# A change to a kernel

A Trainium2 kernel in raw Bass. Each change is traced through the code before it is run; then its result is given, and at the end why.

## The inputs

From the reference program:

~~~python
D_MODEL = 1024
BATCH = 1
SEQ = 512
DEPTH = 1
EPS = 1e-6
POOL_WINDOWS = (2, 4, 8, 16)
POOL_GROUPS = 4
POOL_WIDTH = D_MODEL // 2
POOL_GROUP_DIM = POOL_WIDTH // POOL_GROUPS
DN_HEADS = 8
DN_HEAD_DIM = 128
DN_WIDTH = DN_HEADS * DN_HEAD_DIM
CONV_WIDTH = 4
CHUNK = 64
PEER_HEADS = 8
N_KEYS = 128
N_EXPERTS = N_KEYS * N_KEYS
PEER_TOPK = 16
PEER_HALF = 128
PEER_QUERY_DIM = 2 * PEER_HALF
PEER_BLOCK = 64
SPLIT_POINTS = (
    POOL_WIDTH,
    POOL_WIDTH + 3 * DN_WIDTH,
    POOL_WIDTH + 4 * DN_WIDTH,
    POOL_WIDTH + 4 * DN_WIDTH + DN_HEADS,
    POOL_WIDTH + 4 * DN_WIDTH + 2 * DN_HEADS,
    POOL_WIDTH + 4 * DN_WIDTH + 2 * DN_HEADS + D_MODEL,
)
IN_COLS = POOL_WIDTH + 4 * DN_WIDTH + 2 * DN_HEADS + 2 * D_MODEL
SSD_HEADS = 16
SSD_HEAD_DIM = 64
SSD_INNER = SSD_HEADS * SSD_HEAD_DIM
SSD_GROUPS = 2
SSD_STATE = 128
SSD_CONV = 4
SSD_SCAN_CHUNK = CHUNK
CONV_DIM = SSD_INNER + 2 * SSD_GROUPS * SSD_STATE
SB_HEADS = 16
SB_HEAD_DIM = 64
SB_BLOCK = 128
def setup_inputs(seed=0):
    out = dict(first_inputs(seed))
    for name, value in second_inputs(seed + 1).items():
        if name != "x":
            out[name + "_2"] = value
    return out
def setup_inputs(seed=0):
    import zlib
    import numpy as np
    out = dict(_drawn_inputs(seed))
    spreads = {}
    factors = {'b_gate_2': 8.0, 'conv_b_2': 3.309}
    for name, (base, spread) in spreads.items():
        noise = np.random.default_rng([zlib.crc32(name.encode()), seed]).standard_normal(out[name].shape)
        drawn = base * np.exp(spread * noise) if base else spread * noise
        out[name] = __import__('jax').numpy.asarray(drawn.astype(out[name].dtype))
    for name, factor in factors.items():
        out[name] = (out[name] * factor).astype(out[name].dtype)
    return out
~~~

## The kernel

This version passes the check below. Parts that the changes do not touch are left out, as marked.

~~~python
from contextlib import ExitStack, contextmanager
import numpy as np
import concourse.bass as bass
from concourse import mybir
ALU = mybir.AluOpType
ACT = mybir.ActivationFunctionType
AX = mybir.AxisListType
F32 = mybir.dt.float32
F32R = mybir.dt.float32r
U32 = mybir.dt.uint32
P = 128
D = 1024
S = 512
# ... lines 14 to 22 left out
N_KEYS = 128
# ... lines 24 to 49 left out
MISC, RAW_AT, SPLIT_AT, X_AT, R = 0, 6, 14, 22, 38
# ... lines 51 to 59 left out
    def at(self, name, page, shape, dt=F32):
        self.names += 1
        assert page + int(np.prod(shape[1:])) * 4 / PAGE <= N_PAGES, (name, page, shape)
        return self.nc.alloc_sbuf_tensor_at(f"{name}_{self.names}", list(shape), dt,
                                            offset=SBUF_FROM + int(page * PAGE))
    def const(self, name, shape, dt=F32):
        at = self.consts_end
# ... lines 67 to 76 left out
        before = self.nc.snapshot_sems()
# ... lines 78 to 82 left out
        at = COLS[name][0] + i
# ... lines 84 to 150 left out
class TokenNorm:
# ... lines 152 to 165 left out
        self.scaled, self.turned, self.columned, self.high, self.low, self.small_used, self.small_loaded = (
            g.sem(x) for x in ("scaled", "turned", "columned", "x_high", "x_low", "small_used", "small_loaded"))
# ... lines 168 to 198 left out
    def scale_by_scalar(self, act, t):
# ... lines 200 to 203 left out
        act.activation(self.rows[:, t % 2, :], self.g.h[:, t, :], ACT.Copy,
                       scale=self.rs[:, r, t:t + 1]).then_inc(self.scaled, 1)
    def scale(self, dve, t):
# ... lines 207 to 233 left out
    def split_columns(self, act, t):
        for half in range(2):
            k = 2 * t + half
            act.wait_ge(self.columned, k + 1)
            act.activation(self.g.xh[:, TT * half:TT * half + TT, t * P:t * P + P], self.col[:, k % 2, :, :],
                           ACT.Copy).then_inc(self.high, 1)
    def columns(self, dve, t, weight, lows=True):
        g = self.g
        for half in range(2):
            k = 2 * t + half
            dve.wait_ge(self.turned, k + 1)
# ... lines 245 to 357 left out
def constants(g):
# ... lines 359 to 374 left out
    g.first_gates = g.sem("first_gates")
# ... lines 376 to 380 left out
def delta_front(g, act_buf, rows_ps):
# ... lines 382 to 421 left out
    read, summed, done, cleared, silu, squared, rows_summed = (g.sem(x) for x in (
        "bank_read", "conv_step", "conv_out", "pad_cleared", "silu_done", "squared", "rows_summed"))
    soft, rows_cleared, turned, tail, last_spread, rate_made, root, rows_high, rows_low, mask_made = (
# ... lines 425 to 443 left out
    with ExitStack() as stack:
# ... lines 445 to 448 left out
        first, second, third = (b1, b4), (b2, b5), (b3, b6)
# ... lines 450 to 458 left out
        with nc.Block() as block:
# ... lines 460 to 470 left out
            def _(pe):
# ... lines 472 to 547 left out
                def product(h, lv):
# ... lines 549 to 606 left out
                for j in range(N_CONV):
                    pe.wait_ge(g.low_split, base + j + 1)
                    if j >= 4:
                        pe.wait_ge(read, j - 3)
                    mm_columns(g, pe, base + j, tiles_in[j % 4][:, :]).then_inc(g.tile_used, 1)
                    if j == 3:
                        pe.wait_ge(soft, 11)
                        for c in range(TT):
                            pe.transpose(cols_ps[:, c * P:c * P + 64], rows[0:64, c * P:c * P + P], g.ident[0:64, 0:64])\
                              .then_inc(turned, 1)
# ... lines 617 to 625 left out
                pe.wait_ge(read, N_CONV - 1)
                spreads(0)
                fill(0, 0, 4)
                pe.wait_ge(read, N_CONV)
# ... lines 630 to 694 left out
            def _(act):
# ... lines 696 to 713 left out
                def grow(h):
                    act.wait_ge(m["diffed"], h + 1)
                    act.activation(per(bufs[h % 2]["qg"]), first[h % 2][:, :], ACT.Exp).then_inc(m["grown"], 1)
# ... lines 717 to 729 left out
                for j in range(N_CONV):
                    split_high(g, act, 0, j + 2)
                    if j == 0:
                        act.activation(neg_a[0:8, :], g.heads[0:8, 0:1], ACT.Exp).then_inc(rate_made, 1)
                        act.wait_ge(soft, 1)
                        act.activation(t[0:8, :], v[0:8, :], ACT.Abs).then_inc(soft, 1)
                        act.wait_ge(soft, 2)
                        act.activation(t[0:8, :], t[0:8, :], ACT.Exp, scale=-1.0).then_inc(soft, 1)
                        act.wait_ge(soft, 3)
                        act.activation(t[0:8, :], t[0:8, :], ACT.Ln, bias=1.0).then_inc(soft, 1)
# ... lines 740 to 754 left out
                    act.activation(pre[:, j % 2, 3:], tiles_in[j % 4][:, :], ACT.Copy).then_inc(read, 1)
# ... lines 756 to 762 left out
                    if j == 21:
                        act.wait_ge(root, 8)
                        act.activation(rows_h[:, :], rows[:, :], ACT.Copy).then_inc(rows_high, 1)
                finish(N_CONV - 1)
                for k in range(HEADS // 2):
# ... lines 768 to 776 left out
                    for lv in range(1, LEVELS):
                        for s in range(2):
                            b = bufs[s]
                            act.wait_ge(m["crossed"], at_level(h + s, lv - 1, LEVELS - 1))
                            act.activation(per(b["x"]), second[s][:, :], ACT.Copy).then_inc(m["cross_read"], 1)
                        if lv < LEVELS - 1:
                            for s in range(2):
                                b = bufs[s]
                                act.wait_ge(m["inv_turned"], at_level(h + s, lv - 1, LEVELS - 2))
                                act.activation(per(b["inv"]), third[s][:, :], ACT.Copy).then_inc(m["inv_made"], 1)
# ... lines 787 to 795 left out
                    for s in range(2):
                        act.wait_ge(m["w_made"], h + s + 1)
                        act.activation(per(bufs[s]["w"]), second[s][:, :], ACT.Copy).then_inc(m["w_read"], 1)
# ... lines 799 to 803 left out
                    for s in range(2):
                        act.wait_ge(m["out_made"], at_level(h + s, TT - 1, TT))
                        if k == 3:
                            act.wait_ge(o_summed, h + s - 1)
                            act.activation(sq[:, s, :], second[s][:, :], ACT.Square).then_inc(o_squared, 1)
                        act.activation(act_buf[:, Q + h + s, :], second[s][:, :], ACT.Copy).then_inc(m["head_done"], 1)
# ... lines 810 to 812 left out
                for q in range(n_windows):
                    act.wait_ge(pool_scaled, q + 1)
                    act.activation(g.ph[:, q, :], pool_y[:, q, :], ACT.Copy).then_inc(p_high, 1)
                evict(N_FILL + 1)
                for h in range(HEADS):
                    act.wait_ge(y_made, h + 1)
                    act.activation(g.yh[:, h, :], y[:, h % 3, :], ACT.Copy).then_inc(y_high, 1)
# ... lines 820 to 822 left out
            def _(pool):
                steps_done = 0
                def did(ins):
                    nonlocal steps_done
                    ins.then_inc(window_step, 1)
# ... lines 828 to 898 left out
            def _(dve):
# ... lines 900 to 904 left out
                for j in range(N_CONV):
# ... lines 906 to 926 left out
                    if j == 4:
                        dve.wait_ge(turned, TT)
# ... lines 929 to 947 left out
                    dve.wait_ge(read, j + 1)
                    for k in range(TAPS):
                        tap = g.cols[:, w + k:w + k + 1]
                        if k == 0:
                            if j >= 2:
                                dve.wait_ge(silu, j - 1)
                            ins = dve.tensor_scalar(mixed[:, b, :], pre[:, b, 0:S], tap, None, ALU.mult)
                        else:
                            dve.wait_ge(summed, 3 * j + k)
                            ins = dve.scalar_tensor_tensor(out=mixed[:, b, :], in0=pre[:, b, k:k + S], scalar=tap,
                                                           in1=mixed[:, b, :], op0=ALU.mult, op1=ALU.add)
                        ins.then_inc(summed if k < 3 else done, 1)
                dve.wait_ge(silu, N_CONV)
                ident = g.ident[:, :].unsqueeze(1).to_broadcast([P, TT, P])
                for k in range(HEADS // 2):
                    h0 = 2 * k
                    tiles = fillers(k)
                    for h in (h0, h0 + 1):
                        b, s = bufs[h % 2], h % 2
                        dve.wait_ge(m["sum_spread"], h + 1)
                        for c in range(TT):
                            ins = dve.tensor_scalar(b["dec"][:, c, :], chunks(first[s])[:, c, :], sum_c[:, h, c:c + 1],
                                                    0.0, ALU.subtract, ALU.min)
                        ins.then_inc(m["diffed"], 1)
# ... lines 972 to 979 left out
                    for h in (h0, h0 + 1):
# ... lines 981 to 983 left out
                        dve.tensor_tensor(per(b["db"]), per(b["dec"]), first[s][:, :], ALU.mult).then_inc(m["betad"], 1)
                        dve.wait_ge(m["grams"], h + 1)
                        dve.wait_ge(m["betad"], h + 1)
                        dve.tensor_tensor(per(b["d"]), second[s][:, :], per(b["db"]), ALU.mult).then_inc(m["lowered"], 1)
# ... lines 988 to 1020 left out
                    for c in range(TT - 1):
                        for h in (h0, h0 + 1):
                            b, s = bufs[h % 2], h % 2
                            dve.wait_ge(m["state_made"], at_level(h, c, TT - 1))
                            if c == 0:
                                dve.tensor_copy(b["st"][:, :], chunks(first[s])[:, c, :]).then_inc(m["state_added"], 1)
# ... lines 1027 to 1062 left out
def merge(g, a, a_chunks, b, rows_from, ready, page, bias=None):
# ... lines 1064 to 1066 left out
    gate = g.at("gate", R + 52, [P, 2, S])
# ... lines 1068 to 1080 left out
    with ExitStack() as stack:
        banks = g.banks(stack, 4, "merge")
        with nc.Block() as block:
# ... lines 1084 to 1100 left out
            def _(act):
                for p, (n, kind) in enumerate(tiles):
                    split_high(g, act, 0, p + 2)
                    if is_gate(kind):
# ... lines 1105 to 1107 left out
                        b_col = g.col(bias, n + DC * (kind // 2)) if bias else 0.0
                        act.activation(gate[:, kind // 2, :], banks[p % 4][:, :], ACT.Sigmoid,
                                       bias=b_col).then_inc(gated, 1)
                    if kind == IN_B:
                        act.wait_ge(both, n + 1)
                        act.activation(g.mh[:, n, :], m[:, 2, :], ACT.Copy).then_inc(high, 1)
            @block.vector
            def _(dve):
                for p, (n, kind) in enumerate(tiles):
# ... lines 1117 to 1122 left out
                    else:
                        by = gate[:, j, :]
# ... lines 1125 to 1133 left out
def mm_rows(pe, hi, lo, bank, xh, xl, half, start, stop):
    w = slice(half * 512, half * 512 + 512)
# ... lines 1136 to 1143 left out
def out_split_high(g, act, slots, c):
    t = g.base + c
    act.wait_ge(g.raw_loaded[t % RAW], 16 * (t // RAW + 1))
    act.activation(slots.high[c], g.raw[:, t % RAW, :], ACT.Copy).then_inc(g.high_split, 1)
# ... lines 1148 to 1152 left out
def out_bank(g, pe, slots, q, bank, done):
    w = slice(q // 2 * P, q // 2 * P + P)
# ... lines 1155 to 1165 left out
def mix_out_norm(g, weight, keys_page):
    nc, base = g.nc, g.base
    slots = OutSlots(g, (R + 20, R + 24, R + 28, R + 32, R + 36, R + 40))
    g.keys = g.at("keys", keys_page, [P, 2 * HEADS, N_KEYS])
    done, added, keys_loaded = g.sem("out_done"), g.sem("rows_added"), g.sem("keys_loaded")
    with ExitStack() as stack:
        out = g.banks(stack, 3, "out")
        norm = TokenNorm(g, R + 44, stack, 4)
        with nc.Block() as block:
# ... lines 1175 to 1202 left out
            def _(dve):
                for c in range(2, N_OUT):
                    out_split_low(g, dve, slots, c)
                for t in range(TT):
# ... lines 1207 to 1211 left out
                    norm.scale(dve, t)
# ... lines 1213 to 1218 left out
def mix_out_finish(g):
# ... lines 1220 to 1226 left out
    done, loaded, summed, root, scaled, added, stored = (g.sem(x) for x in (
        "out_done", "post_loaded", "summed", "root", "scaled", "added", "stored"))
    with ExitStack() as stack:
        out = g.banks(stack, 2 * TT, "out")
        with nc.Block() as block:
            @block.sync
            def _(sp):
                sp.dma_start(wp[:, :], g.io["norm_post"]).then_inc(loaded, 16)
                stream_load_each(g, sp, N_OUT)
                for q in range(2 * TT):
                    rows, w = slice(q // 2 * P, q // 2 * P + P), slice(q % 2 * 512, q % 2 * 512 + 512)
                    sp.wait_ge(added, q + 1)
                    sp.dma_start(g.io["out"][rows, w], res[:, q // 2, w]).then_inc(stored, 16)
                sp.wait_ge(stored, 16 * 2 * TT)
# ... lines 1241 to 1260 left out
            def _(dve):
# ... lines 1262 to 1264 left out
                for t in range(TT):
# ... lines 1266 to 1276 left out
                    for q in (2 * t, 2 * t + 1):
                        w = slice(q % 2 * 512, q % 2 * 512 + 512)
                        dve.scalar_tensor_tensor(out=res[:, t, w], in0=out[q][:, :], scalar=rs, in1=wp[:, w],
                                                 op0=ALU.mult, op1=ALU.mult).then_inc(scaled, 1)
                    for q in (2 * t, 2 * t + 1):
                        w = slice(q % 2 * 512, q % 2 * 512 + 512)
# ... lines 1283 to 1285 left out
def past(eng, sem, count, passed):
    eng.wait_ge(sem, count)
    eng.sem_inc(passed, 1)
def top16(dve, n, values, work, best, at, picked, passed, count, meanwhile=None):
# ... lines 1290 to 1293 left out
    past(dve, picked, count + n, passed)
# ... lines 1295 to 1298 left out
    past(dve, picked, count + 2 * n, passed)
    for r in range(n):
        dve.max(best[:, r, 8:16], work(r)).then_inc(picked, 1)
    past(dve, picked, count + 4 * n, passed)
    for r in range(n):
        dve.max_index(at[:, r, 8:16], best[:, r, 8:16], work(r)).then_inc(picked, 1)
    return count + 5 * n
N_CAND = 80
QUAD = 4
GROUP = 32
QUADS = S // QUAD
# ... lines 1310 to 1316 stand in the diff
def tiles_done():
    done, chunk = {}, FIRST_DOWN * DC
    for t in range(TT):
        for _ in range(AT_ONCE[t]):
            chunk += DC
            done.setdefault(-1 - t, []).append(chunk // DC - 1)
        for q in range(PER_TILE):
            for _ in range(spread_chunks(t, q)):
                chunk += 1
                if chunk % DC == 0:
                    done.setdefault(t * PER_TILE + q, []).append(chunk // DC - 1)
    return done, chunk // DC
def peer_route(g):
# ... lines 1330 to 1333 left out
    score = g.at("score", R + 6, [P, 2, TT, N_KEYS])
    key_work = g.at("key_work", R + 40, [P, TT, N_KEYS])
    key_best = g.at("key_best", R + 44, [P, 2, TT, TOPK])
    key_where = g.at("key_where", R + 45, [P, 2, TT, TOPK], U32)
    stage = [g.at("stage0", R, [P, N_KEYS, GROUP]), g.at("stage1", H_AT, [P, N_KEYS, GROUP])]
    g.gate = g.at("gate", R, [P, S // GROUP, 4, GROUP])
# ... lines 1340 to 1342 left out
    first = g.at("first", R + 36, [P, S])
    gate = g.at("gate", R + 37, [P, S])
    second = g.at("second", R + 38, [P, S])
    count = g.at("count", R + 39, [P, N_KEYS])
# ... lines 1347 to 1349 left out
    hot2 = g.at("hot2", R + 40, [P, 4, QUAD, N_KEYS])
    hot1 = g.at("hot1", R + 44, [P, 4, QUAD, N_KEYS])
    cand = g.at("cand", R + 48, [P, HEADS, N_CAND])
    work = g.at("work", R + 49.25, [P, HEADS, N_CAND])
    best = g.at("best", R + 50.5, [P, HEADS, TOPK])
    where = g.at("where", R + 50.75, [P, HEADS, TOPK], U32)
    part = g.at("part", R + 51, [P, 2, hk], U32)
# ... lines 1357 to 1375 stand in the diff
        return v.rearrange("p (h k) -> p h k", k=TOPK)
    with ExitStack() as stack:
        qb = g.banks(stack, 4, "query")
        sb = g.banks(stack, 4, "score")
        down, bank = qb[0:3], qb[3]
        with nc.Block() as block:
            @block.sync
# ... lines 1383 to 1392 stand in the diff
                def score_tile(j):
                    pe.wait_ge(q_read, j + 1)
                    if j >= 4:
                        pe.wait_ge(s_read, j - 3)
                    for t in range(TT):
                        last = pe.matmul(sb[j % 4][:, t * P:t * P + P], query[:, j % 2, t * P:t * P + P],
                                         keys[:, j, :], start=True, stop=True)
                    last.then_inc(scored, 1)
                for j in range(N_QUERY):
                    pe.wait_ge(g.low_split, base + j + 1)
                    mm_columns(g, pe, base + j, qb[j % 4][:, :], stop=FIRST)
                    if j:
                        score_tile(j - 1)
                    mm_columns(g, pe, base + j, qb[j % 4][:, :], start=FIRST).then_inc(g.tile_used, 1)
                score_tile(N_QUERY - 1)
                chunk = 0
                def down_chunk():
# ... lines 1410 to 1412 left out
                    if c == 0:
                        pe.wait_ge(g.low_split, base + N_QUERY + j + 1)
                        pe.wait_ge(activated, j + 1)
# ... lines 1416 to 1418 left out
                def turn(t):
                    pe.wait_ge(chosen_made, TOPK * (t + 1) + 1)
                    pe.wait_ge(step, steps_of * (t + 1))
                    if t:
                        pe.wait_ge(kept, 3 * t)
                    for k in range(2):
                        for r in range(TOPK):
                            pe.matmul(bank[:, k * P:k * P + P], chosen[:, r, k * hk:k * hk + hk], ident_r[:, :],
                                      start=(r == 0), stop=(r == TOPK - 1), skip_group_check=True)
                    pe.transpose(bank[:, 2 * P:3 * P], res[:, :], g.ident[:, :]).then_inc(turned, 1)
# ... lines 1429 to 1435 stand in the diff
                        ins = pe.matmul(sb[n % 4][:, k * P:k * P + P], hot2[:, n % 4, k, :], hot1[:, n % 4, k, :],
                                        start=True, stop=True)
                    ins.then_inc(product, 1)
                for _ in range(FIRST_DOWN * DC):
                    down_chunk()
                for t in range(TT):
# ... lines 1442 to 1444 left out
                    for q in range(PER_TILE):
                        multiply(t * PER_TILE + q)
                        for _ in range(spread_chunks(t, q)):
                            down_chunk()
                for _ in range((EARLY - n_spread) * DC):
                    down_chunk()
            @block.scalar
            def _(act):
                for j in range(N_QUERY):
# ... lines 1454 to 1457 left out
                    act.activation(query[:, j % 2, :], qb[j % 4][:, :], ACT.Copy).then_inc(q_read, 1)
# ... lines 1459 to 1461 left out
                    act.activation(score[:, j % 2, :, :].rearrange("p t k -> p (t k)"), sb[j % 4][:, :],
                                   ACT.Copy).then_inc(s_read, 1)
                def down_done(j):
                    split_high(g, act, 0, N_QUERY + j + 2)
                    tile_done(g, act, 0, N_QUERY + j)
                    act.activation(g.early[:, j, :], down[j % 3][:, :], ACT.Gelu).then_inc(activated, 1)
# ... lines 1468 to 1481 stand in the diff
                    if j == 3:
                        grow(0)
                act.wait_ge(h_saved, 16)
                for t in range(TT):
                    act.wait_ge(kept, 3 * t + 3)
# ... lines 1487 to 1492 stand in the diff
                        last_row(t * PER_TILE + q)
                    for j in done_at.get(-1 - t, ()):
                        down_done(j)
                    for q in range(PER_TILE):
                        n = t * PER_TILE + q
                        grp, at = divmod(n, per_group)
                        past(act, product, n + 1, act_passed)
                        if q + 4 < PER_TILE:
                            distance(n + 4)
                        if at == 0 and grp >= 2:
                            act.wait_ge(stored[grp % 2], 16 * (grp // 2))
                        act.activation(stage[grp % 2][:, :, at * QUAD:at * QUAD + QUAD],
                                       sb[n % 4][:, :].rearrange("p (t e) -> p e t", e=N_KEYS),
                                       ACT.Copy).then_inc(read, 1)
                        if q + 4 < PER_TILE:
                            last_row(n + 4)
                        if at == per_group - 1:
                            act.wait_ge(read, n + 1)
                            act.dma_start(g.gates[grp], stage[grp % 2][:, :, :]).then_inc(stored[grp % 2], 16)
                        for j in done_at.get(n - 1, ()):
                            if q:
                                down_done(j)
                        if q == 24 and t + 1 < TT:
                            grow(t + 1)
                    for j in done_at.get(t * PER_TILE + PER_TILE - 1, ()):
# ... lines 1518 to 1523 stand in the diff
                          allow_small_or_imprecise_dtypes=True).then_inc(counted, 1)
                for j in range(N_QUERY):
                    split_low(g, pool, 0, j + 2)
                    past(pool, key_picked, per_half * (j + 1), pool_passed)
                    for to, src, at in ((vals, key_best, j), (keyno, key_where, j % 2 * HEADS + j // 2)):
                        pool.tensor_copy(to[:, :, at, :], src[:, j % 2, :, :]).then_inc(key_kept, 1)
                def low(j):
                    split_low(g, pool, 0, N_QUERY + j + 2)
                def rows(n):
# ... lines 1533 to 1543 stand in the diff
                for t in range(TT):
                    pool.wait_ge(kept, 3 * t + 3)
                    for q in range(PER_TILE):
                        n = t * PER_TILE + q
                        if q == 4:
                            for j in done_at.get(-1 - t, ()):
                                low(j)
# ... lines 1551 to 1554 left out
                    for q in range(PER_TILE - 6, PER_TILE):
                        for j in done_at.get(t * PER_TILE + q, ()):
                            low(j)
                for j in range(n_spread, EARLY):
                    low(j)
            @block.vector
            def _(dve):
# ... lines 1562 to 1569 left out
                dve.tensor_copy(ident_r[:, :], g.ident[:, :]).then_inc(chosen_made, 1)
                dve.wait_ge(key_kept, 2 * N_QUERY)
                made = 0
                def rows(upto):
                    nonlocal made
                    if made >= upto * PER_TILE:
                        return
                    n = made
# ... lines 1578 to 1591 stand in the diff
                    for r, out in enumerate((first, second, gate)):
                        dve.tensor_copy(out[:, t * P:t * P + P], bank[:, r * P:r * P + P]).then_inc(kept, 1)
                    dve.wait_ge(kept, 3 * t + 3)
                def pick(t):
                    v1, v2 = vals[:, t, 0::2, :], vals[:, t, 1::2, :]
                    dve.tensor_tensor(cand[:, :, 0:TOPK], v1[:, :, 0:1].to_broadcast([P, HEADS, TOPK]), v2,
                                      ALU.add).then_inc(summed, 1)
                    dve.tensor_tensor(cand[:, :, TOPK:TOPK + 56].rearrange("p h (a b) -> p h a b", b=8),
                                      v1[:, :, 1:8].unsqueeze(3).to_broadcast([P, HEADS, 7, 8]),
                                      v2[:, :, 0:8].unsqueeze(2).to_broadcast([P, HEADS, 7, 8]),
                                      ALU.add).then_inc(summed, 1)
                    dve.tensor_tensor(cand[:, :, TOPK + 56:], v1[:, :, 8:TOPK],
                                      v2[:, :, 0:1].to_broadcast([P, HEADS, 8]), ALU.add).then_inc(summed, 1)
# ... lines 1605 to 1632 left out
                    dve.tensor_tensor(heads(res[:, :]), best[:, :, :], best[:, :, 0:1].to_broadcast([P, HEADS, TOPK]),
# ... lines 1634 to 1642 left out
                    dve.scalar_tensor_tensor(out=tail_b[:, :], in0=partf[:, 0, :], scalar=9.0, in1=partf[:, 1, :],
                                             op0=ALU.is_equal, op1=ALU.mult).then_inc(step, 1)
                    dve.tensor_scalar(eight[:, :], partf[:, 0, :], 1.0, 8.0, ALU.is_equal, ALU.mult).then_inc(step, 1)
# ... lines 1646 to 1654 left out
                    for r in range(TOPK):
                        dve.scalar_tensor_tensor(
                            out=chosen[:, r, :].rearrange("p (j k) -> p j k", k=TOPK),
                            in0=ranks[:, :, :].rearrange("p a (h k) -> p (a h) k", k=TOPK), scalar=float(r),
                            in1=keyno[:, t, :, r].unsqueeze(2).to_broadcast([P, n_halves, TOPK]),
                            op0=ALU.is_equal, op1=ALU.mult).then_inc(chosen_made, 1)
# ... lines 1661 to 1667 left out
                    dve.tensor_tensor(heads(res[:, :]), heads(res[:, :]),
                                      total[:, 1, :].unsqueeze(2).to_broadcast([P, HEADS, TOPK]),
                                      ALU.mult).then_inc(step, 1)
                for t in range(TT):
                    pick(t)
                    while made < t * PER_TILE:
# ... lines 1674 to 1679 left out
    before = n - n_banks if n >= n_banks else max(m for m in range(n_up) if m % n_banks == n) - n_up
    return n_banks + before + 1
def mm_up(g, pe, out, wh, wl, pair, q):
    rows = slice(q // 2 * P, q // 2 * P + P)
# ... lines 1684 to 1693 left out
def peer_early(g):
    nc, base = g.nc, g.base
    SL, B, UP = 4, 4, 6
    four_slots(g)
    gate = g.gate
# ... lines 1699 to 1704 left out
    with ExitStack() as stack:
        up = g.banks(stack, UP, "up")
        with nc.Block() as block:
            @block.sync
            def _(sp):
                def load_gates(b):
                    sp.wait_ge(weighed, b + (B + 1))
                    sp.dma_start(gate[:, :, :, :], g.gates[:, :, bass.ds(b + B, B), :]
# ... lines 1713 to 1739 left out
            def _(act):
                def high(b, j):
                    act.wait_ge(weighed, b + (j + 2))
                    act.activation(wh[:, j, :], w[:, j % 2, :], ACT.Copy).then_inc(w_high, 1)
# ... lines 1744 to 1757 left out
            def _(dve):
                def weights(b, j):
                    if not (isinstance(b, int) and j < 2):
                        dve.wait_ge(w_low, b + (j - 1))
                    dve.tensor_tensor(w[:, j % 2, :].rearrange("p (n t) -> p n t", t=GROUP),
                                      g.early[:, bass.ds(b + j, 1), :].rearrange("p o (n t) -> p (o n) t", t=GROUP),
                                      gate[:, :, j, :], ALU.mult).then_inc(weighed, 1)
# ... lines 1765 to 1779 left out
                dve.wait_ge(g.first_gates, 16)
# ... lines 1781 to 1802 left out
def peer_experts(g, dt_ps, norm_weight, small, first_weight, rows_to):
    nc, base = g.nc, g.base
    B = 4
    n_blocks = N_KEYS - EARLY
    LOOPS = n_blocks // B - 1
    H = S // 2
    first = base + 1
    gate = g.at("gate", R, [P, S // GROUP, B, GROUP])
# ... lines 1811 to 1825 left out
    (gates_loaded, d_high, d_low, d_used, activated, weighed, w_high, w_low, s_made, t_made, own_made, raw_high, raw_low,
     t43_high, t43_low, late_high, late_low, half_done, summed, added, zeroed) = (g.sem(x) for x in (
         "gates_loaded", "down_high", "down_low", "down_used", "activated", "weighed", "w_high", "w_low", "s_made",
         "t_made", "own_made", "raw_high", "raw_low", "t43_high", "t43_low", "late_high", "late_low", "half_done", "summed",
         "added", "zeroed"))
    joined, up_high, up_low, last_high, last_low, last_done, last_added, wn_loaded, weighted, stored = (g.sem(x) for x in (
# ... lines 1832 to 1851 left out
    with ExitStack() as stack:
# ... lines 1853 to 1856 left out
        with nc.Block() as block:
            @block.sync
            def _(sp):
# ... lines 1860 to 1891 left out
                for t in range(TT):
                    sp.wait_ge(weighted, t + 1)
                    sp.dma_start(rows_to[t * P:t * P + P, :], g.h[:, t, :]).then_inc(stored, 16)
                sp.wait_ge(stored, 16 * TT)
            @block.tensor
            def _(pe):
                def down_tile(q, j):
                    pe.wait_ge(d_low, 4 * q + (j + 1))
                    pe.wait_ge(activated, 4 * q + (j + 1))
# ... lines 1901 to 1907 left out
                def product(q, x, u, p):
# ... lines 1909 to 1970 left out
            def _(act):
                def high_down(q, k, j):
                    loaded(act, q, k)
                    act.wait_ge(d_used, 4 * q + (j - 1))
                    act.activation(g.high[j % 2], raw(k), ACT.Copy).then_inc(d_high, 1)
                def gelu(q, j, free):
                    act.wait_ge(d_used, 4 * q + (j + 1))
                    act.wait_ge(w_low, 6 * q + free)
                    act.activation(wt[:, j % 4, :], down[j % 2][:, :], ACT.Gelu).then_inc(activated, 1)
                def raw_first(q, p):
                    loaded(act, q, UP_AT[p][0])
                    act.activation(uh[:, p, 0, :], raw(UP_AT[p][0])[:, 0:512], ACT.Copy).then_inc(raw_high, 1)
                def raw_second(q, p):
                    loaded(act, q, UP_AT[p][1])
                    act.activation(uh[:, p, 1:4:2, :], blocks(raw(UP_AT[p][1])), ACT.Copy).then_inc(raw_high, 1)
                def high_t43(q, p):
                    act.wait_ge((t_made, own_made)[p], 4 * q + 4)
                    act.activation(uh[:, p, 2:5:2, :], t43[:, :, :], ACT.Copy).then_inc(t43_high, 1)
                def high_a11(q, p):
                    act.wait_ge(weighed, 4 * q + (2 * p + 1))
                    act.activation(wh[:, p, 0, :], wt[:, 2 * p, 0:H], ACT.Copy).then_inc(w_high, 1)
                def high_a2(q, p):
                    act.wait_ge(weighed, 4 * q + (2 * p + 2))
                    act.activation(wh[:, p, 1:3, :], blocks(wt[:, 2 * p + 1, :]), ACT.Copy).then_inc(w_high, 1)
                def high_s43(q, p):
                    act.wait_ge(s_made, 8 * q + (4 * p + 4))
                    act.activation(wh[:, p, 3:5, :], sums[:, p, 2:4, :], ACT.Copy).then_inc(w_high, 1)
                def late(p):
                    act.activation(uh[:, p, 0:2, :], t12[:, p, :, :], ACT.Copy).then_inc(late_high, 1)
                    act.activation(wh[:, p, 0:2, :], sums[:, p, 0:2, :], ACT.Copy).then_inc(late_high, 1)
                act.sem_inc(d_high, 2)
                act.sem_inc(activated, 2)
# ... lines 2003 to 2032 left out
                def up_tile(e, k):
                    loaded(act, LOOPS, k)
                    act.activation(whole_uh[:, e, :], raw(k), ACT.Copy).then_inc(up_high, 1)
                def weight(e):
                    act.wait_ge(weighed, 4 * LOOPS + e + 1)
                    act.activation(whole_wh[:, e, :], wt[:, e, :], ACT.Copy).then_inc(last_high, 1)
                def next_tile(k, j):
                    loaded(act, LOOPS, k)
                    act.wait_ge(d_used, 4 * LOOPS + j + 1)
                    act.activation(g.high[j % 2], raw(k), ACT.Copy).then_inc(g.high_split, 1)
# ... lines 2043 to 2077 left out
            def _(dve):
# ... lines 2079 to 2082 left out
                def weigh(q, j):
                    dve.wait_ge(activated, 4 * q + (j + 3))
                    w = wt[:, j, :].rearrange("p (n t) -> p n t", t=GROUP)
                    dve.tensor_tensor(w, w, gate[:, :, j, :], ALU.mult).then_inc(weighed, 1)
# ... lines 2087 to 2197 left out
                def next_tile(k, j):
                    dve.wait_ge(g.high_split, first + 8 * LOOPS + k + 1)
# ... lines 2200 to 2258 left out
def project_ssd(g, act_buf, rows_ps):
# ... lines 2260 to 2274 left out
    read, summed, done, cleared, silu = (g.sem(x) for x in (
        "bank_read", "conv_step", "conv_out", "pad_cleared", "silu_done"))
    soft, turned, tail, spread, rate = (g.sem(x) for x in ("softplus", "turned", "scalars", "last_spread", "rate"))
    with ExitStack() as stack:
# ... lines 2279 to 2281 left out
        with nc.Block() as block:
# ... lines 2283 to 2286 left out
            def _(pe):
                for j in range(N_PROJ2A):
                    pe.wait_ge(g.low_split, base + j + 1)
                    if j >= 4:
                        pe.wait_ge(read, j - 3)
                    mm_columns(g, pe, base + j, out[j % 4][:, :]).then_inc(g.tile_used, 1)
                    if j == 3:
                        pe.wait_ge(soft, 12)
                        for c in range(TT):
                            pe.transpose(cols_ps[:, c * P:c * P + 64], g.rows[:, c * P:c * P + P],
                                         g.ident[0:64, 0:64]).then_inc(turned, 1)
# ... lines 2298 to 2303 left out
            def _(act):
                def finish(j):
                    n = j - n_plain
                    act.wait_ge(done, n + 1)
                    act.activation(act_buf[:, j, :], mixed[:, j % 2, :], ACT.Silu,
                                   bias=g.col("conv2_b", n)).then_inc(silu, 1)
                for j in range(N_PROJ2A):
                    split_high(g, act, 0, j + 2)
                    if j == 0:
                        act.activation(neg_a[:, :], g.heads[:, 2:3], ACT.Exp).then_inc(rate, 1)
                        act.wait_ge(soft, 2)
                        act.activation(t[:, :], v[:, :], ACT.Abs).then_inc(soft, 1)
                        act.wait_ge(soft, 3)
                        act.activation(t[:, :], t[:, :], ACT.Exp, scale=-1.0).then_inc(soft, 1)
                        act.wait_ge(soft, 4)
                        act.activation(t[:, :], t[:, :], ACT.Ln, bias=1.0).then_inc(soft, 1)
# ... lines 2320 to 2326 left out
                    if j < n_plain:
                        act.activation(act_buf[:, SZ + j, :], out[j % 4][:, :], ACT.Silu).then_inc(read, 1)
# ... lines 2329 to 2333 left out
                    act.activation(pre[:, j % 2, 3:], out[j % 4][:, :], ACT.Copy).then_inc(read, 1)
# ... lines 2335 to 2338 left out
            def _(dve):
                dve.memset(pre[:, :, 0:3], 0.0).then_inc(cleared, 1)
                for j in range(N_PROJ2A):
# ... lines 2342 to 2358 left out
                    if j == 4:
                        dve.wait_ge(turned, TT)
# ... lines 2361 to 2374 left out
                    dve.wait_ge(read, j + 1)
                    for k in range(TAPS):
                        tap = g.col("conv2", TAPS * n + k)
                        if k == 0:
                            if n >= 2:
                                dve.wait_ge(silu, n - 1)
                            ins = dve.tensor_scalar(mixed[:, b, :], pre[:, b, 0:S], tap, None, ALU.mult)
                        else:
                            dve.wait_ge(summed, 3 * n + k)
                            ins = dve.scalar_tensor_tensor(out=mixed[:, b, :], in0=pre[:, b, k:k + S], scalar=tap,
                                                           in1=mixed[:, b, :], op0=ALU.mult, op1=ALU.add)
                        ins.then_inc(summed if k < 3 else done, 1)
                dve.wait_ge(tail, 6)
    g.base += N_PROJ2A
def ssd(g, act_buf, v_buf):
# ... lines 2390 to 2411 left out
    with ExitStack() as stack:
# ... lines 2413 to 2417 left out
        with nc.Block() as block:
# ... lines 2419 to 2492 left out
            def _(act):
                for q in range(SSD_GROUPS):
                    act.wait_ge(m["prepared"], q + 1)
                    act.activation(flat(scores[q]), prep[0][:, :], ACT.Copy).then_inc(m["scores_read"], 1)
                    act.activation(flat(b_rows[q]), prep[1][:, :], ACT.Copy).then_inc(m["b_read"], 1)
                for n in range(n_pairs):
                    act.wait_ge(m["x_turned"], n)
                    act.activation(flat(x), act_buf[:, n + SX, :], ACT.Copy).then_inc(m["x_copied"], 1)
# ... lines 2501 to 2508 left out
                    act.activation(v_buf[:, AV + n, :], prep[n % 2][:, :], ACT.Copy).then_inc(m["v_read"], 1)
# ... lines 2510 to 2519 left out
            def _(dve):
# ... lines 2521 to 2525 left out
                def decays(n, first=False):
                    if not first:
                        dve.wait_ge(m["attended"], 2 * n)
                    for s in range(2):
                        dve.wait_ge(m["exp_made"], 2 * n + (s + 1))
                        for c in range(TT):
                            ins = dve.tensor_scalar(dec[s][:, c, :], chunks(wide[s])[:, c, :],
                                                    g.sum_c[:, bass.ds(2 * n + s, 1), c], 0.0, ALU.subtract,
                                                    ALU.min)
                        ins.then_inc(m["diffed"], 1)
                def prepare(n, q, last=False):
                    dve.wait_ge(m["x_turned"], n + 1)
                    for out, cols in ((xleft, g.left_c), (xdt, g.dt_c)):
                        for s in range(2):
                            src = xb[:, :].rearrange("p (c h d) -> p h c d", h=2, d=64)[:, s, :, :]
                            dst = out[:, :, :].rearrange("p c (h d) -> p h c d", d=64)[:, s, :, :]
                            ins = dve.tensor_tensor(
                                dst, src, cols[:, bass.ds(2 * n + s, 1), :].rearrange("p o c -> p (o c)")
                                .unsqueeze(2).to_broadcast([P, TT, 64]), ALU.mult)
                        ins.then_inc(m["x_scaled"], 1)
# ... lines 2546 to 2585 left out
def project_attention(g, ssd_buf, act_buf):
# ... lines 2587 to 2594 left out
    read, squared, summed, root, scaled, high, low = (g.sem(x) for x in (
# ... lines 2596 to 2598 left out
    with ExitStack() as stack:
        out = g.banks(stack, 4, "proj")
        means = g.banks(stack, SSD_GROUPS, "mean")
        with nc.Block() as block:
# ... lines 2603 to 2606 left out
            def _(pe):
                for j in range(N_PROJ2B):
                    pe.wait_ge(g.low_split, base + j + 1)
                    if j >= 4:
                        pe.wait_ge(read, j - 3)
# ... lines 2612 to 2617 left out
            def _(act):
# ... lines 2619 to 2624 left out
                for j in range(N_PROJ2B):
# ... lines 2626 to 2632 left out
                    if j < DC:
                        act.activation(act_buf[:, AK + j, :], out[j % 4][:, :], ACT.Copy).then_inc(read, 1)
                    elif j < 2 * DC:
                        act.activation(act_buf[:, AZ + j - DC, :], out[j % 4][:, :], ACT.Silu).then_inc(read, 1)
                    else:
                        act.wait_ge(scaled, j - 2 * DC + 1)
                        act.activation(act_buf[:, AQ + j - 2 * DC, :], out[j % 4][:, :], ACT.Copy,
                                       scale=64 ** -0.5).then_inc(read, 1)
                    n = j - HIGH
                    if 0 <= n < DC:
                        act.wait_ge(scaled, n + 1)
                        act.activation(g.yh[:, n, :], y[:, n % 2, :], ACT.Copy).then_inc(high, 1)
# ... lines 2645 to 2671 left out
def stick_breaking(g, act_buf):
# ... lines 2673 to 2690 left out
    with ExitStack() as stack:
# ... lines 2692 to 2697 left out
        with nc.Block() as block:
# ... lines 2699 to 2774 left out
            def _(pool):
                def mask(buf, sem):
                    pool.sem_inc(pool_passed, 1)
                    for kb in range(TT):
                        v = buf[:, OFF[kb]:OFF[kb] + P]
                        ins = pool.affine_select(out=v, in_=v, compare_op=ALU.is_gt, fill=0.0, base=0,
# ... lines 2781 to 2797 left out
            def _(dve):
# ... lines 2799 to 2807 left out
                def gate(n):
# ... lines 2809 to 2926 left out
~~~

## The check

Each version is built for the chip and then run in the instruction-level simulator with its race detector on. The run must end, and the outputs must be finite and agree with the reference within bounds. A version can fail by a data race, a semaphore race, a deadlock, NaN or inf, wrong values, a read of memory that it has not written, or a refusal by the build. The simulator fills memory that was never written with NaN and refuses most reads of bytes that still belong to an earlier tile.

## Change 1, to the kernel above

~~~diff
--- before.py
+++ after.py
@@ -1310,7 +1310,7 @@
 PER_TILE = QUADS // TT
 FIRST_DOWN = 5
 AT_ONCE = (1, 1, 1, 0)
-SPREAD = (4, 4, 3, 2)
+SPREAD = (4, 3, 2, 2)
 def spread_chunks(t, q):
     n = SPREAD[t] * DC
     return n * (q + 1) // PER_TILE - n * q // PER_TILE
@@ -1357,19 +1357,20 @@
     partf = g.at("partf", R + 51.5, [P, 2, hk])
     tail_b = g.at("tail_b", R + 52.5, [P, hk])
     eight = g.at("eight", R + 52.75, [P, hk])
+    less = g.at("less", R + 56.5, [P, P])
     chosen = g.at("chosen", R + 48, [P, TOPK, 2 * hk], F32R)
     ranks = g.at("ranks", R + 56, [P, 2, hk])
     g.gates = nc.dram_tensor("gates", [S // GROUP, P, N_KEYS, GROUP], F32, kind="Internal").ap()
     saved = nc.dram_tensor("h_saved", [S, D], F32, kind="Internal").ap().rearrange("(t p) d -> p t d", p=P)
-    FIRST, BY_POOL = 3, 2
+    FIRST = 3
     per_half, per_pick, steps_of = 5 * TT, 5 * HEADS, 13
     done_at, n_spread = tiles_done()
     (passed, pool_passed, act_passed, q_read, scored, s_read, key_picked, key_kept, counted, summed, picked, step, grown,
-     chosen_made, turned, kept, activated, second_made, first_made, third_made, apart, product, read, h_saved) = (
+     chosen_made, turned, kept, activated, second_made, first_made, last_made, apart, negated, product, read, h_saved) = (
         g.sem(x) for x in (
             "passed", "pool_passed", "act_passed", "query_read", "scored", "score_read", "key_picked", "key_kept",
             "counted", "summed", "picked", "pick_step", "exp_done", "chosen", "turned", "kept", "activated", "second_hot",
-            "first_hot", "second_hot_by_act", "apart", "product", "read", "h_saved"))
+            "first_hot", "first_hot_by_act", "apart", "negated", "product", "read", "h_saved"))
     stored = [g.sem(f"stored{s}") for s in range(2)]
     per_group = GROUP // QUAD
     def heads(v):
@@ -1383,10 +1384,7 @@
             def _(sp):
                 sp.dma_start(saved, g.h[:, :, :]).then_inc(h_saved, 16)
                 stream_load_each(g, sp, N_QUERY + EARLY)
-                for s in range(2):
-                    sp.wait_ge(stored[s], 16 * S // GROUP // 2)
-                sp.dma_start(g.gate[:, :, :, :], g.gates[:, :, 0:4, :].rearrange("n p e t -> p n e t"))\
-                  .then_inc(g.first_gates, 16)
+                sp.wait_ge(stored[1], 16 * S // GROUP // 2)
                 sp.dma_start(g.h[:, :, :], saved).then_inc(g.rows_back, 16)
             @block.tensor
             def _(pe):
@@ -1429,7 +1427,7 @@
                 def multiply(n):
                     pe.wait_ge(second_made, n + 1)
                     pe.wait_ge(first_made, n + 1)
-                    pe.wait_ge(third_made, n + 1)
+                    pe.wait_ge(last_made, n + 1)
                     if n >= 4:
                         pe.wait_ge(read, n - 3)
                     for k in range(QUAD):
@@ -1468,14 +1466,19 @@
                 def grow(t):
                     act.wait_ge(step, steps_of * t + 1)
                     act.activation(res[:, :], res[:, :], ACT.Exp).then_inc(grown, 1)
+                def negate(t):
+                    act.activation(less[:, :], gate[:, t * P:t * P + P], ACT.Copy, scale=-1.0).then_inc(negated, 1)
                 def distance(n):
                     t = n * QUAD + QUAD - 1
-                    act.activation(hot2[:, n % 4, QUAD - 1, :], count[:, :], ACT.Abs, scale=-1.0,
-                                   bias=second[:, t:t + 1]).then_inc(apart, 1)
+                    act.activation(hot1[:, n % 4, QUAD - 1, :], count[:, :], ACT.Abs, scale=-1.0,
+                                   bias=first[:, t:t + 1]).then_inc(apart, 1)
                 def last_row(n):
+                    act.wait_ge(negated, n // PER_TILE + 1)
                     act.wait_ge(apart, n + 1)
-                    hot = hot2[:, n % 4, QUAD - 1, :]
-                    act.activation(hot, hot, ACT.Relu, scale=-1.0, bias=1.0).then_inc(third_made, 1)
+                    t = n * QUAD + QUAD - 1
+                    hot = hot1[:, n % 4, QUAD - 1, :]
+                    act.activation(hot, hot, ACT.Relu, scale=less[:, t % P:t % P + 1],
+                                   bias=gate[:, t:t + 1]).then_inc(last_made, 1)
                 act.sem_inc(activated, 3)
                 for j in range(FIRST_DOWN):
                     down_done(j)
@@ -1487,6 +1490,8 @@
                     act.wait_ge(counted, 1)
                     if t:
                         act.wait_ge(product, t * PER_TILE)
+                        act.wait_ge(last_made, t * PER_TILE)
+                    negate(t)
                     for q in range(4):
                         distance(t * PER_TILE + q)
                     for q in range(4):
@@ -1518,6 +1523,11 @@
                         down_done(j)
                 for j in range(n_spread, EARLY):
                     down_done(j)
+                    if j == n_spread + 1:
+                        for s in range(2):
+                            act.wait_ge(stored[s], 16 * S // GROUP // 2)
+                        act.dma_start(g.gate[:, :, :, :], g.gates[:, :, 0:4, :].rearrange("n p e t -> p n e t"))\
+                           .then_inc(g.first_gates, 16)
             @block.gpsimd
             def _(pool):
                 pool.iota(count[:, :], pattern=[[1, N_KEYS]], base=0, channel_multiplier=0,
@@ -1533,11 +1543,9 @@
                     if n >= 4:
                         pool.wait_ge(product, n - 3)
                     pool.sem_inc(pool_passed, 1)
-                    for k in range(BY_POOL):
-                        at = n * QUAD + k
-                        ins = pool.tensor_scalar(hot2[:, n % 4, k, :], count[:, :], second[:, at:at + 1], None,
-                                                 ALU.is_equal)
-                    ins.then_inc(second_made, 1)
+                    pool.tensor_tensor(hot2[:, n % 4, :, :], count[:, :].unsqueeze(1).to_broadcast([P, QUAD, N_KEYS]),
+                                       second[:, n * QUAD:n * QUAD + QUAD].unsqueeze(2).to_broadcast([P, QUAD, N_KEYS]),
+                                       ALU.is_equal).then_inc(second_made, 1)
                 for j in range(FIRST_DOWN):
                     low(j)
                 pool.wait_ge(counted, 1)
@@ -1578,14 +1586,10 @@
                     made += 1
                     if n >= 4:
                         dve.wait_ge(product, n - 3)
-                    for k in range(QUAD):
+                    for k in range(QUAD - 1):
                         at = n * QUAD + k
                         ins = dve.tensor_scalar(hot1[:, n % 4, k, :], count[:, :], first[:, at:at + 1],
                                                 gate[:, at:at + 1], ALU.is_equal, ALU.mult)
-                    for k in range(BY_POOL, QUAD - 1):
-                        at = n * QUAD + k
-                        ins = dve.tensor_scalar(hot2[:, n % 4, k, :], count[:, :], second[:, at:at + 1], None,
-                                                ALU.is_equal)
                     ins.then_inc(first_made, 1)
                 def keep(t):
                     dve.wait_ge(turned, t + 1)
~~~

### Trace

1. The hunks, in order.
- `SPREAD` goes from (4,4,3,2) to (4,3,2,2), which alters `spread_chunks`, `done_at` and `n_spread`.
- New buffer `less` at R+56.5, [P,P]. `BY_POOL` is dropped. `third_made` becomes `last_made`, and `negated` is new.
- SP drops its `stored[0]` wait and the `g.gate` load. It keeps `stored[1]` and the `g.h` reload.
- PE waits on `last_made`.
- Activation: `negate` is new. `distance` and `last_row` move from `hot2` row 3 to `hot1` row 3.
- Tile start: a `last_made` wait and a `negate(t)` call are added.
- Tail: at `j == n_spread + 1` activation waits for both `stored` and issues the `g.gate` DMA.
- Pool: one `tensor_tensor` writes all four rows of `hot2`.
- DVE: rows 0 to 2 of `hot1` only.

2. Schedule. QUADS = 128 and PER_TILE = 32. Before, the sum was 5+3+13 = 21; now 5+3+11 gives `n_spread` = 19.
- t=0: tile 5 at once, then tiles 6, 7, 8, 9 end at q = 7, 15, 23, 31.
- t=1: tile 10 at once. With 24 chunks, `24*(q+1)//32` reaches 8 at q=10, 16 at q=21 and 24 at q=31, for tiles 11, 12, 13.
- t=2: tile 14 at once, then 15 and 16 at q = 15 and 31.
- t=3: 17 and 18 at q = 15 and 31.

Every tile ends on a multiple of DC = 8, so `chunk // DC` = 19 exactly. PE's tail is `(EARLY - 19) * DC`, and the activation and pool tails both start at 19, so the three agree.

3. Can the sparser schedule deadlock? PE starts tile j after `low_split` base+N_QUERY+j+1, which `low(j-2)` supplies, since `low(j)` splits N_QUERY+j+2.
- Tile 12 starts after q=10 of t=1 and needs `low(10)`, which pool runs at `q == 4`.
- Tile 14 needs `low(12)`, ended at q=21, in the same t at the latest.
- Tile 15 needs `low(13)`, which falls in pool's tail over the last six quads of t=1. That tail needs no later product.
- Tile 16 starts at q=17 of t=2 and needs `low(14)`, run at q=4.
- Tile 18 needs `low(16)`, in the tail of t=2.

The pool lines 1551 to 1554 are left out. The tail range implies a lag of six quads, and the gaps between tile ends only grew from 8 to 11 or 16 quads.

Activation runs `down_done(j)` one quad after the end for a spread tile that ends before q=31, and right after the last quad for one that ends at q=31. At iteration n it waits for product n+1, which PE reaches only after the chunks of quad n-1, so no cycle appears. `activated` starts at 3 for three banks; tile j+1 wants j+2, meaning tile j-2 is finished, and that call is earlier in activation's order.

4. Space and overlap of `less`. `first` at R+36 and `gate` at R+37 are 2048 bytes each, so a page is 2048 bytes. `chosen` is 16*256*4 = 16384 bytes, R+48 to R+56. `ranks` is 1024 bytes, R+56 to R+56.5. `less` is 512 bytes, R+56.5 to R+56.75. No printed buffer of this function lies there. The places of `vals`, `keyno` and `res` are left out, so an overlap with those cannot be checked; growth is small.

5. Who writes `less` before `last_row` reads it? `negate(t)` follows `act.wait_ge(kept, 3 * t + 3)`. `keep(t)` issues three copies (`first`, `second`, `gate`), so `gate[:, t*P:t*P+P]` is complete. `last_row(n)` waits `negated >= n // 32 + 1`: n=0 wants 1, n=31 wants 1, n=32 wants 2. `negate` has run 1 and 2 times by then. Column `t % P` for n=32 is token 131, column 3, and `less` holds tokens 128 to 255. The index is right.

6. Is `less` overwritten under a reader? At t=1 `act.wait_ge(last_made, 32)` precedes `negate(1)`, and quads 0 to 31 give 32 increments. `distance(n + 4)` and `last_row(n + 4)` are guarded by `q + 4 < PER_TILE`, so no row of the next tile is made early. This closes on the new wait.

7. Values of the activation row. `distance` gives |first - key|. `last_row` gives Relu(-g*d + g). At d=0 it is g. At d=1 the Trainium skill (ScalarE: Activation LUTs) states one fused multiply-add with a single rounding, so -g+g is exactly 0. At d of 2 or more it is negative for positive g, hence 0. This needs g >= 0: `res` passes through `ACT.Exp` and is multiplied by `total[:, 1]`. The lines making `total` are left out, but a normaliser over positive terms is positive. `first` was compared by `is_equal` with integers, so it is already an exact integer. Scale and bias as [128,1] operands are legal.

8. `hot1` row 3 reuse. `distance(n+4)` writes slot n%4 after `past(act, product, n + 1, act_passed)`, so quad n's matmuls are complete. The first four quads of tile t follow `product >= 32*t`. In-place Relu waits `apart >= n + 1`, and `apart` counts `distance` in order. DVE writes bytes of rows 0 to 2 only, so it is disjoint from row 3. `key_best` at R+44 and `key_where` at R+45 cover 512 bytes each, row 0 of slots 0 and 1. Row 3 does not touch them, and `kept >= 3` is after DVE's `key_kept` wait anyway.

9. `hot2` by pool. Shapes are [P,4,128] for output and both broadcasts, all SBUF, fp32. Each core works within its own partitions. `second` is covered by pool's `kept` wait, `count` by `counted`, and slot reuse by `product >= n - 3`. `key_work` at R+40 was DVE's before `kept`. Legality of a comparison as a pool `tensor_tensor`: the Trainium skill does not say. The removed pool instruction used the same ALU operation in `tensor_scalar`, and `tensor_tensor` on pool is described, so only a small doubt about a build refusal remains.

10. PE readers. `multiply(n)` waits `second_made`, `first_made` and `last_made` at n+1. Their producers cover all of `hot2`, rows 0 to 2 of `hot1`, and row 3 of `hot1`. DVE's increment sits on the k=2 instruction, the last of its strict FIFO. All eight operands are covered.

11. The moved DMA. `stored[s]` gets 8 DMAs of 16 = 128 = `16 * 512 // 32 // 2`. Reuse waits keep one DMA in flight per semaphore, so 128 means all have landed. `g.gate` is 8192 bytes at R, over `stage0`; both waits precede the DMA, covering the DRAM read and the overwrite. These DMAs were issued earlier on activation, so no cycle. Does j=20 occur? PE formerly spread 21 tiles into `g.early`, so EARLY is at least 21 and range(19, EARLY) holds 20.

12. SP's reduced wait. `g.h` overlaps `stage1` at H_AT, covered by `stored[1] >= 128`. `saved` is complete because activation waited `h_saved` before any store. In `peer_early`, SP's `load_gates` waits on `weighed`. DVE's `g.first_gates` wait at 16 is still printed there, and that increment follows both `stored` waits. Later reads of `g.gates` are therefore ordered through that chain.

13. Weighing. No fault was met. The riskiest new access is the write of `less` at each tile start, closed by `act.wait_ge(last_made, t * PER_TILE)`, followed by the `g.gate` DMA, closed by its two `stored` waits. Remaining doubts are the unseen neighbours of R+56.5 and the pool comparison. The forecast is a pass.

Verdict before the run: it passes the check (chance of passing: 86 in 100).

### Result

The version was refused by the build.

~~~text
AssertionError: tensor_tensor on nc.gpsimd: is_equal with in0 dt.float32, in1 dt.float32 and out dt.float32 has no Pool-engine datapath: with a floating-point out the Pool engine runs only pow, or add, subtract and mult on floating-point inputs (neuron-cc: NCC_IBIR766 "the Pool engine only supports pow/add/subtract/mult for float TensorTensor", or NCC_IXCG966 / NCC_IXCG083 when in0 is a 32- or 64-bit integer); use nc.vector.tensor_tensor
  line 78, in run: result = stage(self, *args, **kw)
  line 1531, in peer_route: @block.gpsimd
  line 1562, in _: rows(n)
  line 1546, in rows: pool.tensor_tensor(hot2[:, n % 4, :, :], count[:, :].unsqueeze(1).to_broadcast([P, QUAD, N_KEYS]),
~~~

## Trying a fix

Step 9 left this open as a small doubt: the message names `is_equal` in `tensor_tensor` on `nc.gpsimd` with dt.float32 out as having no datapath. Line 1546, in `rows`, is the only such printed call. The repair can keep `hot2` made by pool in an accepted form, and the unmodified kernel already built pool's `tensor_scalar` with `is_equal`.

~~~diff
--- before.py
+++ after.py
@@ -1544,7 +1544,9 @@
                         pool.wait_ge(product, n - 3)
                     pool.sem_inc(pool_passed, 1)
-                    pool.tensor_tensor(hot2[:, n % 4, :, :], count[:, :].unsqueeze(1).to_broadcast([P, QUAD, N_KEYS]),
-                                       second[:, n * QUAD:n * QUAD + QUAD].unsqueeze(2).to_broadcast([P, QUAD, N_KEYS]),
-                                       ALU.is_equal).then_inc(second_made, 1)
+                    for k in range(QUAD):
+                        at = n * QUAD + k
+                        ins = pool.tensor_scalar(hot2[:, n % 4, k, :], count[:, :], second[:, at:at + 1], None,
+                                                 ALU.is_equal)
+                    ins.then_inc(second_made, 1)
                 for j in range(FIRST_DOWN):
                     low(j)
~~~

Each row is compared with its token's column of `second` by an instruction form that built before, so the refusal goes. `second_made` still rises once per quad, on the fourth row, and the four rows are disjoint with the same `product` and `kept` waits. Pool remains sole writer of `hot2`. The refusal came before any simulation, so the main risk is a hidden second fault: a left-out buffer over `less`, or a left-out wait tied to the old schedule. Chance of passing: 85 in 100.

The patched version passed the check.

The pass confirms that Pool's four `tensor_scalar` comparisons per quad build, and that the order around `hot2`, `less` and the moved `g.gate` load holds in the simulator; the patched version was not run on a chip. The patch cures the fault and adds no wait. It gives up only the single broadcast instruction: Pool still makes every row of `hot2`. No other printed place needs mending.

## Why change 1 failed

The rule comes from the message: legality on Pool belongs to the instruction form, operation and dtypes together. `count`, `second` and `hot2` all take the default `dt=F32` of `g.at`, so the comparison falls outside what the float `tensor_tensor` form accepts. Shapes, semaphores and ordering play no part. Before the change, the Pool comparisons that made rows of `hot2` used `tensor_scalar`, a form that this restriction does not cover.

On a chip. The build refuses this version, so no program exists and nothing reaches a chip.

The trace in hindsight. Step 9 met the deciding line and let it through: "The removed pool instruction used the same ALU operation in `tensor_scalar`, and `tensor_tensor` on pool is described, so only a small doubt about a build refusal remains." It took an operation legal in one instruction form as very likely legal in another on the same engine. The description it leaned on, the Trainium skill's GPSIMD Engine Reference, treats a `TENSOR_TENSOR` add, which does not vouch for a comparison. With the build's rule known, the printed engine, form, operation and dtypes settle the refusal.

Step 3 also misstates a count. It says the gaps "only grew from 8 to 11 or 16 quads". For t=1 the gap grew from 8 to about 11 quads, for t=2 from about 11 to 16, and for t=0 and t=3 it did not change. No verdict depends on it. Step 13 ranked the ordering of `less` and of the `g.gate` DMA above the legality question that was still open; the patched version passed with both as the change left them.

To carry over. When a change puts a `tensor_tensor` on Pool, whether new or in place of another form, check the operation and dtypes against what Pool accepts in that form: per the message, a float-output `tensor_tensor` there takes only pow, or add, subtract and mult on float inputs, so `is_equal` is refused.
